# A change to a kernel

A Trainium2 kernel in Tile. Each change is traced through the code before it is run; then its result is given, and at the end why.

## The inputs

From the reference program:

~~~python
D_MODEL = 1024
BATCH = 1
SEQ = 512
DEPTH = 2
DEC_BATCH = 8
DEC_SEQ = 8
PAST_LEN = 2048
PAGE_SIZE = 128
N_A = DEPTH // 2
N_B = DEPTH - N_A
CONV_K = 31
FFN_CONV_K = 3
D_FF = 2816
N_HEADS = 16
N_KV_HEADS = 4
HEAD_DIM = 64
GROUP = N_HEADS // N_KV_HEADS
WINDOW = 128
N_BUCKETS = 32
MAX_DISTANCE = 128
PLE_DIM = 256
EPS = 1e-6
SCALE = HEAD_DIM ** -0.5
NEG = -1e30
kernel_name = "yoco_conformer_swa_sink_decoder_step"
_drawn_inputs = setup_inputs
def setup_inputs(seed: int = 0) -> dict:
    key = jax.random.key(seed)
    ks = iter(jax.random.split(key, 48))
    def nrm(shape, scale):
        return jax.random.normal(next(ks), shape, jnp.float32) * scale
    def gain(shape):
        return 1.0 + nrm(shape, 0.05)
    D, F = D_MODEL, D_FF
    QD = N_HEADS * HEAD_DIM
    KD = N_KV_HEADS * HEAD_DIM
    WB = min(WINDOW, PAST_LEN)
    return {
        'x_prompt': nrm((BATCH, SEQ, D), 1.0),
        'x_sample': nrm((DEC_BATCH, DEC_SEQ, D), 1.0),
        'state_conv': nrm((N_A, DEC_BATCH, CONV_K - 1, D), 0.5),
        'state_ffn': nrm((DEPTH, DEC_BATCH, FFN_CONV_K - 1, 2 * F), 0.5),
        'cache_k': nrm((DEC_BATCH, WB, N_KV_HEADS, HEAD_DIM), 1.0),
        'cache_v': nrm((DEC_BATCH, WB, N_KV_HEADS, HEAD_DIM), 1.0),
        'p_prompt': nrm((DEPTH, BATCH, SEQ, PLE_DIM), 1.0),
        'p_sample': nrm((DEPTH, DEC_BATCH, DEC_SEQ, PLE_DIM), 1.0),
        'g_mix': gain((DEPTH, D)),
        'cm_w_pw1': nrm((N_A, D, 2 * D), D ** -0.5),
        'cm_b_pw1': nrm((N_A, 2 * D), 0.02),
        'cm_w_dw': nrm((N_A, CONV_K, D), CONV_K ** -0.5),
        'cm_b_dw': nrm((N_A, D), 0.02),
        'cm_ln_g': gain((N_A, D)),
        'cm_ln_b': nrm((N_A, D), 0.02),
        'cm_w_pw2': nrm((N_A, D, D), 0.5 * D ** -0.5),
        'cm_b_pw2': nrm((N_A, D), 0.02),
        'at_w_q': nrm((N_B, D, QD), D ** -0.5),
        'at_g_q': gain((N_B, HEAD_DIM)),
        'at_sinks': nrm((N_B, N_HEADS), 1.0),
        'at_w_o': nrm((N_B, QD, D), 0.5 * QD ** -0.5),
        'kv_g': gain((D,)),
        'kv_w_k': nrm((D, KD), D ** -0.5),
        'kv_w_v': nrm((D, KD), D ** -0.5),
        'kv_g_k': gain((HEAD_DIM,)),
        'rel_bias': nrm((N_BUCKETS, N_HEADS), 0.5),
        'g_ffn': gain((DEPTH, D)),
        'ffn_w_up': nrm((DEPTH, D, 2 * F), D ** -0.5),
        'ffn_w_dw': nrm((DEPTH, FFN_CONV_K, 2 * F), FFN_CONV_K ** -0.5),
        'ffn_b_dw': nrm((DEPTH, 2 * F), 0.02),
        'ffn_w_down': nrm((DEPTH, F, D), 0.5 * F ** -0.5),
        'g_ple': gain((DEPTH, D)),
        'ple_w_gate': nrm((DEPTH, D, D), D ** -0.5),
        'ple_w_proj': nrm((DEPTH, PLE_DIM, D), 0.5 * PLE_DIM ** -0.5),
    }
def setup_inputs(seed=0):
    import zlib
    import numpy as np
    out = dict(_drawn_inputs(seed))
    spreads = {}
    factors = {'cm_b_pw1': 2.672,
     'cm_b_dw': 4.489,
     'cm_ln_g': 3.011,
     'cm_ln_b': 8.0,
     'at_g_q': 8.0,
     'at_sinks': 24.988,
     'ffn_b_dw': 5.267,
     'g_ple': 23.325,
     'cm_b_pw2': 3.182}
    for name, (base, spread) in spreads.items():
        noise = np.random.default_rng([zlib.crc32(name.encode()), seed]).standard_normal(out[name].shape)
        drawn = base * np.exp(spread * noise) if base else spread * noise
        out[name] = __import__('jax').numpy.asarray(drawn.astype(out[name].dtype))
    for name, factor in factors.items():
        out[name] = (out[name] * factor).astype(out[name].dtype)
    return out
~~~

## The kernel

This version passes the check below. Parts that the changes do not touch are left out, as marked.

~~~python
from contextlib import ExitStack
import numpy as np
import concourse.bass as bass
import concourse.tile as tile
from concourse import mybir
from concourse.masks import make_identity
from concourse._compat import with_exitstack
F32 = mybir.dt.float32
F32R = mybir.dt.float32r
I32 = mybir.dt.int32
AF = mybir.ActivationFunctionType
ALU = mybir.AluOpType
PSUM = bass.MemoryType.PSUM
DRAM = bass.MemoryType.DRAM
P = 128
D = 1024
KD = D // P
F = 2816
NPAIR = F // P
SEQ, NB, NT = 512, 8, 8
CK = 31
CPE = (0, 0, 31, 0, 0, 31, 8, 8)
DGB = 7
PEAT = {4: 2, 7: 5}
UB = 5
EPS = 1e-6
SCALE = 64 ** -0.5
NEG = -1e30
MAGIC = 1597463007.0
PARTS = (0, 1)
PN = (256, 320)
PTB = ((0, 128), (0, 128, 192))
GROUPS = ((0, 1, 2, 3), (4, 5, 6, 7), (8, 9, 10, 11), (12, 13, 14, 15), (16, 17, 18, 19), (20, 21))
def part_cols(part):
    return [(0, 0, 128), (128, 128, 128)] + ([(256, 192, 64)] if part else [])
def ffn_order():
    seq, pend = [], []
    for p in range(NPAIR + 1):
        if p < NPAIR:
            seq.append(("A", p))
        ready = list(pend)
        if ready:
            seq.append(("DA", ready[0]))
        if p >= 1:
            seq.append(("B", p - 1))
            if ready:
                seq.append(("DB", ready[0]))
                pend.remove(ready[0])
            for gi, g in enumerate(GROUPS):
                if g[-1] == p - 1:
                    pend.append(gi)
    for g in pend:
        seq += [("DA", g), ("DB", g)]
    return seq
def chunk_list():
    L = []
    def cols(key, ph, name, l, c0):
        L.append((key, ph, (8, P), lambda a: a[name][l][:, c0:c0 + P].reshape(8, P, P).transpose(1, 0, 2)))
    def four(key, ph, name, l, c0):
        for hf in range(2):
            L.append((key + (hf,), ph, (4, 256), lambda a, hf=hf: (a[name] if l is None else a[name][l])[hf * 512:(hf + 1) * 512, c0:c0 + 256].reshape(4, P, 256).transpose(1, 0, 2)))
    def row(key, ph, name, l, k):
        L.append((key, ph, (1, D), lambda a: a[name][l][k * P:(k + 1) * P, None, :]))
    def ffn(l):
        for kind, i in ffn_order():
            if kind == "A":
                cols(("up", l, i, 0), "ffn", "ffn_w_up", l, i * P)
                cols(("up", l, i, 1), "ffn", "ffn_w_up", l, F + i * P)
            elif kind == "DA":
                for k in GROUPS[i]:
                    row(("dn", l, k), "ffn", "ffn_w_down", l, k)
        for c in range(4):
            four(("pg", l, c), "ffn", "ple_w_gate", l, c * 256)
# ... lines 74 to 90 left out
def column_list():
    v = lambda x: np.asarray(x).reshape(-1, P)
    twice = lambda x: np.tile(np.asarray(x).reshape(1, 64), (1, 2))
    L = []
    for n, key, i in (("g_mix0", "g_mix", 0), ("g_mix1", "g_mix", 1), ("kv_g", "kv_g", None), ("g_ffn0", "g_ffn", 0),
                      ("g_ffn1", "g_ffn", 1), ("g_ple0", "g_ple", 0), ("g_ple1", "g_ple", 1), ("ln_g", "cm_ln_g", 0),
                      ("ln_b", "cm_ln_b", 0), ("b_dw", "cm_b_dw", 0), ("b_pw2", "cm_b_pw2", 0)):
        L.append((n, 8, lambda a, key=key, i=i: v(a[key] if i is None else a[key][i])))
    L.append(("b_pw1", 16, lambda a: v(a["cm_b_pw1"])))
    L.append(("cw", 248, lambda a: v(a["cm_w_dw"])))
    L.append(("fw", 264, lambda a: v(a["ffn_w_dw"])))
    L.append(("fb", 88, lambda a: v(a["ffn_b_dw"])))
    L.append(("gq", 1, lambda a: twice(a["at_g_q"])))
    L.append(("gk", 1, lambda a: twice(a["kv_g_k"])))
    L.append(("sink", 16, lambda a: np.broadcast_to(a["at_sinks"].reshape(16, 1), (16, P))))
    L.append(("sinkc", 1, lambda a: np.repeat(a["at_sinks"].reshape(1, 16), 8, axis=1)))
    return L
NCOL = sum(n for _, n, _ in column_list())
class Trunk:
    def __init__(self, ctx, tc, a, o):
        self.ctx, self.tc, self.nc, self.a, self.o = ctx, tc, tc.nc, a, o
    def hi(self, out, in_):
        self.nc.scalar.copy(out=out, in_=in_)
    def lo(self, out, in_, hi):
        self.nc.vector.tensor_tensor(out=out, in0=in_, in1=hi.bitcast(F32), op=ALU.subtract)
    def bank(self, name="ps", st=False):
        if st:
            return self.stp.tile([P, 512], F32, tag="st", name=name)
        return self.mmp.tile([P, 512], F32, tag="mm", name=name)
    def mm3(self, out, wh, wl, xh, xl, start, stop):
        mm = self.nc.tensor.matmul
        mm(out, lhsT=wh, rhs=xh, start=start, stop=False)
        mm(out, lhsT=wh, rhs=xl, start=False, stop=False)
        mm(out, lhsT=wl, rhs=xh, start=False, stop=stop)
    def tr(self, out, in_):
        k = in_.shape[0]
        self.nc.tensor.transpose(out=out, in_=in_, identity=self.ident[:k, :k])
    def plan(self):
        self.chunks, self.index = chunk_list(), {}
        for i, c in enumerate(self.chunks):
            self.index[c[0]] = i
        self.loaded = {}
        self.next = 0
        self.live = [0, 0]
        self.cur_phase = None
    def ensure(self, upto, need=-1):
        nc = self.nc
        while self.next < len(self.chunks) and self.next <= upto:
            key, ph, shape, _ = self.chunks[self.next]
            if self.live[0] < self.wn:
                which = 0
            elif ph == self.cur_phase and self.live[1] < self.w2n[ph]:
                which = 1
            else:
# ... lines 145 to 147 left out
            raw = self.rawp.tile([P, 1024], F32, tag="raw", name="raw")
            nc.sync.dma_start(out=raw, in_=self.a["w"][self.next])
            pool = self.w2p if which else self.wp
            h = pool.tile([P, 1024], F32R, tag="wh", name="wh")
            l = pool.tile([P, 1024], F32R, tag="wl", name="wl")
# ... lines 153 to 158 left out
    def w(self, key):
        i = self.index[key]
        self.ensure(i + self.look, i)
        return self.loaded[key][:2]
    def done(self, *keys):
        for key in keys:
            self.live[self.loaded.pop(key)[2]] -= 1
    def phase(self, name, pool=None):
        self.cur_phase = name
        if self.w2n[name]:
            self.w2p = pool
    def rsqrt(self, ps, nb, mul, key):
        nc, sp = self.nc, self.smp
        v = sp.tile([P, nb], F32, tag="rs_v", name="rs_v")
        y = sp.tile([P, nb], F32, tag="rs_y", name="rs_y")
        t = sp.tile([P, nb], F32, tag="rs_t", name="rs_t")
# ... lines 175 to 183 left out
    def bcast_tok(self, y, part):
        nc = self.nc
        n = PN[part]
        dg = self.nmp.tile([P, 320], F32, tag="dg", name="dg")
        for b, (c0, t0, w) in enumerate(part_cols(part)):
            nc.vector.tensor_scalar(out=dg[:, c0:c0 + w], in0=self.ident[:, P - w:], scalar1=y[:, b:b + 1], scalar2=None, op0=ALU.mult)
        R = self.bank("R", st=True)
        nc.tensor.matmul(R[:, :n], lhsT=self.ones, rhs=dg[:, :n], start=True, stop=True)
        return R
    def colsum(self, tiles, part):
        nc = self.nc
        c = self.bank("col", st=True)
        for b, t0 in enumerate(PTB[part]):
            for i, t in enumerate(tiles):
                mm = nc.tensor.matmul(c[:, b:b + 1], lhsT=t[:, t0:t0 + P], rhs=self.ones[:, 0:1], start=i == 0, stop=i == len(tiles) - 1)
                if b + i == 0:
                    self.tc.keep_in_program_order(mm)
        return c
    def sq_acc(self, part, m):
        nc, n = self.nc, PN[part]
        if m == 0:
            self.ss[part] = self.nmp.tile([P, 320], F32, tag=f"ss{part}", name="ss", bufs=1)
            nc.scalar.activation(out=self.ss[part][:, :n], in_=self.h[part][:, 0], func=AF.Square)
            return
        t = self.nmp.tile([P, 320], F32, tag="sq", name="sq")
        nc.scalar.activation(out=t[:, :n], in_=self.h[part][:, m], func=AF.Square)
        nc.vector.tensor_tensor(out=self.ss[part][:, :n], in0=self.ss[part][:, :n], in1=t[:, :n], op=ALU.add)
    def norm_r(self, part):
        c = self.colsum([self.ss[part]], part)
        nb = len(PTB[part])
        y = self.rsqrt(c[:, :nb], nb, 1.0 / D, "n")
        return self.bcast_tok(y, part)
    def norm_apply(self, part, R, g):
        nc, n = self.nc, PN[part]
        hh, hl = self.hn[part]
        for k in range(KD):
            t = self.nmp.tile([P, 320], F32, tag="nt", name="nt")
            nc.vector.scalar_tensor_tensor(out=t[:, :n], in0=self.h[part][:, k], scalar=g[:, k:k + 1], in1=R[:, :n], op0=ALU.mult, op1=ALU.mult)
            self.hi(hh[:, k, 2:2 + n], t[:, :n])
            self.lo(hl[:, k, 2:2 + n], t[:, :n], hh[:, k, 2:2 + n])
    def norm(self, part, g):
        self.norm_apply(part, self.norm_r(part), g)
    def scaled(self, part, m, g):
        nc, n = self.nc, PN[part]
        hh, hl = (x[:, m, 2:2 + n] for x in self.hn[part])
        nc.scalar.mul(out=hh, in_=self.h[part][:, m], mul=g[:, m:m + 1])
        nc.vector.scalar_tensor_tensor(out=hl, in0=self.h[part][:, m], scalar=g[:, m:m + 1], in1=hh.bitcast(F32), op0=ALU.mult, op1=ALU.subtract)
    def rms_rows(self, part, c, pool, tag):
        nc, n = self.nc, PN[part]
        nb = len(PTB[part])
        R = self.bcast_tok(self.rsqrt(c[:, :nb], nb, 1.0 / D, "n"), part)
        r = pool.tile([P, n], F32, tag=f"{tag}{part}", name=tag, bufs=1)
        nc.scalar.copy(out=r, in_=R[:, :n])
        return r
    def sq_col(self, c, part, src, m):
        nc, n = self.nc, PN[part]
        t = self.nmp.tile([P, 320], F32, tag="sq", name="sq")
        nc.scalar.activation(out=t[:, :n], in_=src, func=AF.Square)
        if m == 0:
            nc.tensor.matmul(c[:, :len(PTB[part])], lhsT=self.ones, rhs=self.zero[:, :len(PTB[part])], start=True, stop=False)
        for b, t0 in enumerate(PTB[part]):
            nc.tensor.matmul(c[:, b:b + 1], lhsT=t[:, t0:t0 + P], rhs=self.ones[:, 0:1], start=False, stop=m == KD - 1 and b == len(PTB[part]) - 1)
    def hn_tail(self):
        for i in range(2):
            self.nc.gpsimd.tensor_copy(out=self.hn[1][i][:, :, 0:2], in_=self.hn[0][i][:, :, 256:258].bitcast(F32))
    def lin(self, out, wblk, part, c0=2, n=None, xs=None):
        n = PN[part] if n is None else n
        xh, xl = self.hn[part] if xs is None else xs
        K = len(wblk)
        for k, (wh, wl) in enumerate(wblk):
            self.mm3(out, wh, wl, xh[:, k, c0:c0 + n], xl[:, k, c0:c0 + n], k == 0, k == K - 1)
    def wcols(self, key):
        h, l = self.w(key)
        return [(h[:, k], l[:, k]) for k in range(8)]
    def wfour(self, key, mi):
        r = []
        for hf in range(2):
            h, l = self.w(key + (hf,))
            r += [(h[:, k, mi * P:(mi + 1) * P], l[:, k, mi * P:(mi + 1) * P]) for k in range(4)]
        return r
    def setup(self):
        nc, tc, ctx, a = self.nc, self.tc, self.ctx, self.a
        E = ctx.enter_context
        cp = E(tc.tile_pool(name="cp", bufs=1))
        self.cp = cp
        self.rawp = E(tc.tile_pool(name="rawp", bufs=3))
        self.wn = 4
        self.wp = E(tc.tile_pool(name="wp", bufs=self.wn))
        self.smp = E(tc.tile_pool(name="smp", bufs=2))
        self.nmp = E(tc.tile_pool(name="nmp", bufs=2))
        self.mmp = E(tc.tile_pool(name="mmp", bufs=6, space=PSUM))
        self.stp = E(tc.tile_pool(name="stp", bufs=2, space=PSUM))
        self.drp = E(tc.tile_pool(name="drp", bufs=1, space=DRAM))
        self.w2n = {"conv": 2, "ffn": 4, "att": 0}
        self.look = 4
        self.plan()
        self.ss = [None, None]
        self.ident = cp.tile([P, P], F32, name="ident")
        make_identity(nc, self.ident)
        self.ones = cp.tile([P, P], F32, name="ones")
        nc.vector.memset(self.ones, 1.0)
        self.mean = cp.tile([P, P], F32, name="mean")
        nc.vector.memset(self.mean, 1.0 / D)
        self.zero = cp.tile([P, 4], F32, name="zero")
        nc.vector.memset(self.zero, 0.0)
        self.half = cp.tile([P, 2], F32, name="half")
        nc.vector.memset(self.half, 0.0)
        nc.vector.memset(self.half[0:64, 0:1], 1.0)
        nc.vector.memset(self.half[64:128, 1:2], 1.0)
        self.h = [cp.tile([P, KD, PN[p]], F32, name=f"h{p}") for p in PARTS]
        self.hn = [[cp.tile([P, KD, 2 + PN[p]], F32R, name=f"hn{p}{i}") for i in range(2)] for p in PARTS]
        for i in range(2):
            nc.vector.memset(self.hn[0][i][:, :, 0:2].bitcast(F32), 0.0)
    def columns(self):
        nc, a = self.nc, self.a
        t = self.cp.tile([P, NCOL], F32, name="cols")
        nc.sync.dma_start(out=t, in_=a["cols"])
        self.col = {}
        r = 0
        for n, w, _ in column_list():
            self.col[n] = t[:, r:r + w]
            r += w
        self.gqs = self.cp.tile([P, 1], F32, name="gqs")
        nc.vector.tensor_scalar(out=self.gqs, in0=self.col["gq"], scalar1=SCALE, scalar2=None, op0=ALU.mult)
        self.gk, self.sink, self.sinkc = self.col["gk"], self.col["sink"], self.col["sinkc"]
    def fw_col(self, l, k, blk):
        c = (l * 3 + k) * 44 + blk
        return self.col["fw"][:, c:c + 1]
    def fb_col(self, l, blk):
        c = l * 44 + blk
        return self.col["fb"][:, c:c + 1]
    def load_x(self, part, m):
        self.nc.sync.dma_start(out=self.h[part][:, m:m + 4], in_=self.a[f"x{part}"][:, m:m + 4])
    def norm_x(self, part, sp):
        if part == 0:
            c = self.bank("xcol", st=True)
            for m in range(KD):
                self.scaled(part, m, self.col["g_mix0"])
                self.sq_col(c, part, self.h[part][:, m], m)
            self.Rx = self.rms_rows(part, c, sp, "Rx")
        else:
            for m in range(KD):
                self.sq_acc(part, m)
            self.norm(part, self.col["g_mix0"])
    def bias_table(self, sp):
        nc, a = self.nc, self.a
        tab = sp.tile([32, 16], F32, tag="tab", name="tab", bufs=1)
        nc.gpsimd.dma_start(out=tab, in_=a["rel_bias"])
        oh = sp.tile([32, 384], F32, tag="pst", name="oh")
        nc.gpsimd.dma_start(out=oh, in_=a["c_onehot"])
        ng = sp.tile([16, 384], F32, tag="pst", name="ng")
        nc.gpsimd.dma_start(out=ng, in_=a["c_neg"])
        ps = self.bank("bps", st=True)
        nc.tensor.matmul(ps[0:16, :384], lhsT=tab, rhs=oh, start=True, stop=True)
        nc.vector.tensor_tensor(out=ng, in0=ps[0:16, :384], in1=ng, op=ALU.add)
        self.d_bias = self.drp.tile([16, P, 383], F32, name="d_bias")
        nc.gpsimd.dma_start(out=self.d_bias, in_=ng[:, 0:383].unsqueeze(1).to_broadcast([16, P, 383]))
    def bias_rows(self, out, h0, nh, nq, ns):
        d = self.d_bias
        st = [[P * 383, nh], [382, nq]]
        if out.shape[0] == P and len(out.shape) == 3:
            st = st[::-1]
        self.nc.sync.dma_start(out=out, in_=bass.AP(tensor=d.tensor, offset=d.offset + h0 * P * 383 + 127, ap=st + [[1, ns]]))
    def proj(self, l, part, sp):
        nc, n = self.nc, PN[part]
        raw = sp.tile([P, 2, 320], F32, tag="praw", name="praw", bufs=1)
        self.tc.keep_in_program_order(nc.sync.dma_start(out=raw[:, :, :n], in_=self.a[f"p{part}"][l]))
        pT = [sp.tile([P, 2, n], F32R, tag=f"pT{i}", name="pT", bufs=1) for i in range(2)]
        self.hi(pT[0], raw[:, :, :n])
        self.lo(pT[1], raw[:, :, :n], pT[0])
        for m in range(KD):
            ps = self.bank("proj")
            wb = []
            for k in range(2):
                wh, wl = self.w(("proj", l, k))
                wb.append((wh[:, 0, m * P:(m + 1) * P], wl[:, 0, m * P:(m + 1) * P]))
            self.lin(ps[:, :n], wb, part, c0=0, xs=pT)
            if m % 2 == 0:
                st = sp.tile([P, 2, n], F32, tag="pst", name="pst")
            nc.scalar.copy(out=st[:, m % 2], in_=ps[:, :n])
            if m % 2:
                nc.sync.dma_start(out=self.d_pp[(l, part)][:, m - 1:m + 1], in_=st)
        if part:
            self.done(("proj", l, 0), ("proj", l, 1))
    def conv_stage(self):
        nc, tc, a, o = self.nc, self.tc, self.a, self.o
        self.columns()
        self.ensure(0)
        self.load_x(0, 0)
        self.load_x(0, 4)
        self.ensure(3)
        self.load_x(1, 0)
        self.load_x(1, 4)
        self.d_pp = {(l, p): self.drp.tile([P, KD, PN[p]], F32, name=f"d_pp{l}{p}") for l in range(2) for p in PARTS}
        with tc.tile_pool(name="w2c", bufs=2) as w2, tc.tile_pool(name="cvp", bufs=2) as sp:
            self.phase("conv", w2)
            self.norm_x(0, sp)
            cc = sp.tile([P, KD, 576], F32, tag="cc", name="cc", bufs=1)
            cwh = sp.tile([P, 248], F32R, tag="cwh", name="cwh", bufs=1)
            cwl = sp.tile([P, 248], F32R, tag="cwl", name="cwl", bufs=1)
            self.hi(cwh, self.col["cw"])
            self.lo(cwl, self.col["cw"], cwh)
            ucat = sp.tile([P, KD, 94], F32, tag="ucat", name="ucat", bufs=1)
            us, uhs, cps = {}, {}, {}
            def wcol(t, k, m):
                return t[:, k * 8 + m:k * 8 + m + 1]
            def smp(t, c0, n):
                return t[:, 542:].rearrange("p (b r) -> p b r", b=8)[:, :, c0:c0 + n]
            def pw1(m, part):
                n = PN[part]
                if part == 0:
                    u = sp.tile([P, 846], F32, tag="u", name="u", bufs=UB)
                    us[m] = u
                    if CPE[m]:
                        uhs[m] = [sp.tile([P, 542], F32R, tag=f"uh{i}", name="uh") for i in range(2)]
                    nc.gpsimd.memset(u[:, 0:30], 0.0)
                    tc.keep_in_program_order(nc.sync.dma_start(out=u[:, 542:], in_=a["sc"][m]))
                u = us[m]
                wa, wg = self.wcols(("pw1", m, 0)), self.wcols(("pw1", m, 1))
                pg = self.bank("pg")
                self.lin(pg[:, :n], wg, part)
                pa = self.bank("pa")
                self.lin(pa[:, :n], wa, part)
                sg = sp.tile([P, 320], F32, tag="sg", name="sg")
                if part == 0:
                    nc.vector.tensor_tensor(out=sg[:, :n], in0=pg[:, :n], in1=self.Rx, op=ALU.mult)
                    ua = sp.tile([P, 256], F32, tag="ua", name="ua")
                    nc.vector.tensor_tensor(out=ua, in0=pa[:, :n], in1=self.Rx, op=ALU.mult)
                else:
                    ua = pa
                nc.scalar.activation(out=sg[:, :n], in_=sg[:, :n] if part == 0 else pg[:, :n], func=AF.Sigmoid, bias=self.col["b_pw1"][:, 8 + m:9 + m], scale=1.0)
                ba = self.col["b_pw1"][:, m:m + 1]
                o0 = 30 + part * 256
                nc.vector.scalar_tensor_tensor(out=u[:, o0:o0 + 256], in0=ua[:, 0:256], scalar=ba, in1=sg[:, 0:256], op0=ALU.add, op1=ALU.mult)
                if CPE[m]:
                    h0, h1 = (0, 286) if part == 0 else (286, 542)
                    uh, ul = uhs[m]
                    self.hi(uh[:, h0:h1], u[:, h0:h1])
                    self.lo(ul[:, h0:h1], u[:, h0:h1], uh[:, h0:h1])
                if part:
                    self.done(("pw1", m, 0), ("pw1", m, 1))
                    nc.vector.scalar_tensor_tensor(out=smp(u, 30, 8), in0=ua[:, 256:320].rearrange("p (b t) -> p b t", b=8), scalar=ba, in1=sg[:, 256:320].rearrange("p (b t) -> p b t", b=8), op0=ALU.add, op1=ALU.mult)
                    nc.gpsimd.tensor_copy(out=ucat[:, m, 0:30], in_=u[:, 512:542])
                    nc.gpsimd.tensor_copy(out=ucat[:, m, 30:94].rearrange("p (b t) -> p b t", b=8), in_=smp(u, 30, 8))
                    if m == KD - 1:
                        nc.gpsimd.dma_start(out=o["conv_new"], in_=ucat)
            def taps_pe(m):
                ps = self.bank("cps")
                uh, ul = uhs[m]
                for k in range(CPE[m]):
                    dg = sp.tile([P, 2, P], F32R, tag="dg", name="dg", bufs=DGB)
                    d = nc.scalar.mul(out=dg[:, 0], in_=self.ident, mul=wcol(cwh, k, m).bitcast(F32))
                    tc.keep_in_program_order(d)
                    nc.scalar.mul(out=dg[:, 1], in_=self.ident, mul=wcol(cwl, k, m).bitcast(F32))
                    self.mm3(ps, dg[:, 0], dg[:, 1], uh[:, k:k + 512], ul[:, k:k + 512], k == 0, k == CPE[m] - 1)
                if CPE[m] == CK:
                    nc.scalar.activation(out=cc[:, m, 0:512], in_=ps, func=AF.Identity, scale=1.0, bias=self.col["b_dw"][:, m:m + 1])
                else:
                    cps[m] = ps
            def taps_dve(m, c0, n):
                c = cc[:, m, c0:c0 + n]
                for k in range(CPE[m], CK):
                    x = us[m][:, c0 + k:c0 + k + n]
                    w = wcol(self.col["cw"], k, m)
                    if k == CPE[m]:
                        nc.vector.tensor_scalar(out=c, in0=x, scalar1=w, scalar2=self.col["b_dw"][:, m:m + 1], op0=ALU.mult, op1=ALU.add)
                    else:
                        nc.vector.scalar_tensor_tensor(out=c, in0=x, scalar=w, in1=c, op0=ALU.mult, op1=ALU.add)
                if CPE[m]:
                    nc.vector.tensor_tensor(out=c, in0=cps[m][:, c0:c0 + n], in1=c, op=ALU.add)
            def after(x, y):
                tc.add_manual_dep(x.ins, y.ins.name, mybir.DependencyInfo(mybir.DependencyClass.NoSync, mybir.DependencyReason.DATA), reason="issue_after")
            def taps_smp(m):
                u = us[m]
                for i, (k0, k1) in enumerate(((0, 16), (16, CK))):
                    pr = sp.tile([P, 16, 8, 8], F32, tag="pr", name="pr", bufs=1)
                    for k in range(k0, k1):
                        d = nc.scalar.mul(out=pr[:, k - k0], in_=smp(u, k, 8), mul=wcol(self.col["cw"], k, m))
                        if k == 0:
                            first = tc.keep_in_program_order(d)
                        else:
                            after(d, first)
                    c = cc[:, m, 512:576] if i == 0 else sp.tile([P, 64], F32, tag="pc", name="pc")
                    nc.vector.tensor_reduce(out=c, in_=pr[:, 0:k1 - k0].rearrange("p k b t -> p (b t) k"), axis=mybir.AxisListType.X, op=ALU.add)
                nc.vector.scalar_tensor_tensor(out=cc[:, m, 512:576], in0=c, scalar=self.col["b_dw"][:, m:m + 1], in1=cc[:, m, 512:576], op0=ALU.add, op1=ALU.add)
            def part_c(part):
                return [cc[:, m, part * 256:part * 256 + PN[part]] for m in range(KD)]
            for m in range(KD + 1):
                if m in PEAT:
                    taps_pe(PEAT[m])
                if m < KD:
                    pw1(m, 0)
                    if m == 0:
                        self.norm_x(1, sp)
                        taps_dve(0, 0, 256)
                    if m == 4:
                        self.bias_table(sp)
                        tc.keep_in_program_order(nc.gpsimd.dma_start(out=o["conv_old"], in_=a["state_conv"][0][:, 8:30, :]))
                if m:
                    pw1(m - 1, 1)
                    taps_smp(m - 1)
                    if m == 1:
                        taps_dve(0, 256, 256)
                    elif m < KD - 1 and CPE[m - 1] < CK:
                        taps_dve(m - 1, 0, 512)
            for part in PARTS:
                for m in range(KD - 2, KD):
                    if part == 0 and CPE[m]:
                        taps_pe(m)
                    if CPE[m] < CK:
                        taps_dve(m, part * 256, 256)
                self.layernorm(part_c(part), part)
                if part == 0:
                    for l in range(2):
                        for q in PARTS:
                            self.proj(l, q, sp)
            for c, part in ((0, 0), (1, 0), (0, 1), (1, 1), (2, 0), (3, 0), (2, 1), (3, 1)):
                self.pw2(c, part)
                if part == 0 and c == 3:
                    self.norm(0, self.col["g_ffn0"])
            self.norm(1, self.col["g_ffn0"])
            self.hn_tail()
    def layernorm(self, cc, part):
        nc, n = self.nc, PN[part]
        nb = len(PTB[part])
        hh, hl = self.hn[part]
        R = self.bank("mu", st=True)
        for m in range(KD):
            nc.tensor.matmul(R[:, :n], lhsT=self.mean, rhs=cc[m], start=m == 0, stop=m == KD - 1)
        c2 = self.bank("var", st=True)
        for m in range(KD):
            nc.vector.tensor_tensor(out=cc[m], in0=cc[m], in1=R[:, :n], op=ALU.subtract)
            self.sq_col(c2, part, cc[m], m)
        y = self.rsqrt(c2[:, :nb], nb, 1.0 / D, "ln")
        R = self.bcast_tok(y, part)
        for m in range(KD):
            t = self.nmp.tile([P, 320], F32, tag="nt", name="lnt")
            nc.vector.tensor_tensor(out=t[:, :n], in0=cc[m], in1=R[:, :n], op=ALU.mult)
            nc.scalar.activation(out=t[:, :n], in_=t[:, :n], func=AF.Silu, scale=self.col["ln_g"][:, m:m + 1], bias=self.col["ln_b"][:, m:m + 1])
            self.hi(hh[:, m, 2:2 + n], t[:, :n])
            self.lo(hl[:, m, 2:2 + n], t[:, :n], hh[:, m, 2:2 + n])
    def pw2(self, c, part):
        nc, n = self.nc, PN[part]
        for mi in range(2):
            m = 2 * c + mi
            ps = self.bank("p2")
            self.lin(ps[:, :n], self.wfour(("pw2", c), mi), part)
            nc.vector.scalar_tensor_tensor(out=self.h[part][:, m], in0=ps[:, :n], scalar=self.col["b_pw2"][:, m:m + 1], in1=self.h[part][:, m], op0=ALU.add, op1=ALU.add)
            self.sq_acc(part, m)
        if part:
            self.done(("pw2", c, 0), ("pw2", c, 1))
    def up(self, l, p, part):
        nc, sp = self.nc, self.fp
        n = PN[part]
        cs = []
        for g in range(2):
            blk = g * NPAIR + p
            ps = self.bank("up")
            self.lin(ps[:, :n + 2], self.wcols(("up", l, p, g)), part, c0=0, n=n + 2)
            w0, w1, w2 = (self.fw_col(l, k, blk) for k in range(3))
            b = self.fb_col(l, blk)
            c = sp.tile([P, 336], F32, tag=f"c{g}", name=f"c{g}")
            if part == 0:
                src, m = ps, 256
            else:
                src, m = sp.tile([P, 338], F32, tag="ue", name="ue"), 336
# ... lines 550 to 552 left out
                nc.scalar.copy(out=sv[:, :, 2:10], in_=ps[:, 258:322].rearrange("p (b t) -> p b t", b=8))
                tail = src[:, 256:336]
                tail = bass.AP(tensor=tail.tensor, offset=tail.offset, ap=[tail.ap[0], [10, 9], [1, 2]])
                nc.gpsimd.tensor_copy(out=self.stash[:, :, :, blk], in_=tail)
            nc.scalar.activation(out=c[:, :m], in_=src[:, 0:m], func=AF.Identity, scale=w0, bias=b)
            nc.vector.scalar_tensor_tensor(out=c[:, :m], in0=src[:, 1:m + 1], scalar=w1, in1=c[:, :m], op0=ALU.mult, op1=ALU.add)
            nc.vector.scalar_tensor_tensor(out=c[:, :m], in0=src[:, 2:m + 2], scalar=w2, in1=c[:, :m], op0=ALU.mult, op1=ALU.add)
            if g == 0:
                nc.scalar.activation(out=c[:, :m], in_=c[:, :m], func=AF.Silu)
            cs.append(c)
            if part:
                self.done(("up", l, p, g))
        f = sp.tile([P, 320], F32, tag="f", name="f")
# ... lines 566 to 569 left out
        fh = sp.tile([P, 1, n], F32R, tag=f"fh{part}", name="fh", bufs=6 - part)
        fl = sp.tile([P, 1, n], F32R, tag=f"fl{part}", name="fl", bufs=6 - part)
# ... lines 572 to 574 left out
    def down(self, l, gi, part):
        nc, n = self.nc, PN[part]
        g = GROUPS[gi]
        last = gi == len(GROUPS) - 1
        for m in range(KD):
            ps = self.bank("dn")
            for i, k in enumerate(g):
                wh, wl = self.w(("dn", l, k))
                fh, fl = self.ft[(part, k)]
                self.mm3(ps[:, :n], wh[:, 0, m * P:(m + 1) * P], wl[:, 0, m * P:(m + 1) * P], fh[:, 0], fl[:, 0], i == 0, i == len(g) - 1)
            nc.vector.tensor_tensor(out=self.h[part][:, m], in0=ps[:, :n], in1=self.h[part][:, m], op=ALU.add)
            if last:
                self.sq_acc(part, m)
                self.scaled(part, m, self.col[f"g_ple{l}"])
        if part:
            self.done(*[("dn", l, k) for k in g])
    def ple(self, l, c, part, hook):
        nc, n = self.nc, PN[part]
        for mi in range(2):
            m = 2 * c + mi
            if mi == 0:
                pp = self.fp.tile([P, 2, 320], F32, tag="pp", name="pp", bufs=3)
                nc.sync.dma_start(out=pp[:, :, :n], in_=self.d_pp[(l, part)][:, m:m + 2])
            pg = self.bank("plg")
            self.lin(pg[:, :n], self.wfour(("pg", l, c), mi), part)
            s = self.fp.tile([P, 320], F32, tag="f", name="sgm")
# ... lines 601 to 607 left out
    def y_out(self, part, m):
        if m % 2:
            self.nc.sync.dma_start(out=self.o[f"y{part}"][:, m - 1:m + 1], in_=self.h[part][:, m - 1:m + 1])
    def ffn_stage(self, l):
        nc, tc = self.nc, self.tc
        with tc.tile_pool(name=f"w2f{l}", bufs=4) as w2, tc.tile_pool(name=f"fp{l}", bufs=2) as fp:
# ... lines 614 to 616 left out
            self.sf = fp.tile([P, 704], F32, tag="sf", name="sf", bufs=1)
            self.stash = fp.tile([P, 9, 2, 44], F32, tag="stash", name="stash", bufs=1)
            nc.sync.dma_start(out=self.sf, in_=self.a["sf"][l])
            for i, (kind, x) in enumerate(ffn_order()):
                if kind == "A":
                    self.up(l, x, 0)
                elif kind == "B":
                    self.up(l, x, 1)
                else:
                    part = 0 if kind == "DA" else 1
                    self.down(l, x, part)
                    if x == len(GROUPS) - 1:
                        self.Rp[part] = self.rms_rows(part, self.colsum([self.ss[part]], part), fp, "Rp")
            nc.gpsimd.dma_start(out=self.o["ffn_new"][l], in_=self.stash)
            hook = self.sq_acc if l == 0 else self.y_out
            for c in range(5):
                if c < 4:
                    self.ple(l, c, 0, hook)
                if c:
                    self.ple(l, c - 1, 1, hook)
                if c == 3 and l == 0:
                    self.RA = self.norm_r(0)
                    self.norm_apply(0, self.RA, self.col["kv_g"])
# ... lines 640 to 642 left out
    def head_r(self, src, part, sq_pool):
        nc, n = self.nc, PN[part]
        nb = len(PTB[part])
        J = len(src)
        col = self.bank("hcol", st=True)
        for j, s in enumerate(src):
            t = self.nmp.tile([P, 320], F32, tag="sq", name="hsq")
            nc.scalar.activation(out=t[:, :n], in_=s, func=AF.Square)
            for b, t0 in enumerate(PTB[part]):
                c = b * 2 * J + 2 * j
                nc.tensor.matmul(col[:, c:c + 2], lhsT=t[:, t0:t0 + P], rhs=self.half, start=True, stop=True)
        y = self.rsqrt(col[:, :nb * 2 * J], nb * 2 * J, 1.0 / 64, "h")
        Rs = []
        for j in range(J):
            R = self.bank("hR", st=True)
            ye = sq_pool.tile([P, 3, 2, 64], F32, tag="ye", name="ye")
# ... lines 659 to 661 left out
            for b in reversed(range(nb)):
                t0 = PTB[part][b]
                self.tr(R[:, t0:t0 + P], ye[:, b].rearrange("p h d -> p (h d)"))
            Rs.append(R)
        return Rs
    def kv_part(self, part):
# ... lines 668 to 670 left out
        for m in range(2):
            ps = self.bank("kps")
            self.lin(ps[:, :n], self.wfour(("wk",), m), part)
            kps.append(ps)
        Rs = self.head_r([p[:, :n] for p in kps], part, ap)
        for m in range(2):
            kn = ap.tile([P, 320], F32, tag="kn", name="kn")
# ... lines 678 to 692 left out
        for b, t0 in enumerate(PTB[part]):
            ps = self.bank("vps")
            for k in range(KD):
                wh, wl = self.w(("wv", k // 4))
                xs = [x[:, k, 2 + t0:2 + t0 + P] for x in (hh, hl)]
# ... lines 698 to 700 left out
                mm(ps[:, :256], lhsT=xs[0], rhs=ws[1], start=False, stop=False)
                mm(ps[:, :256], lhsT=xs[1], rhs=ws[0], start=False, stop=k == KD - 1)
            if b < 2:
                blk = part * 2 + b
                self.hi(self.vt[0][:, blk], ps[:, :256])
                self.lo(self.vt[1][:, blk], ps[:, :256], self.vt[0][:, blk])
                if blk == 3:
                    v = ap.tile([P, 256], F32, tag="kt", name="vo", bufs=1)
# ... lines 709 to 715 left out
    def q_part(self, kv, part):
        nc, n, ap = self.nc, PN[part], self.ap
        qps = []
        for mi in range(2):
            ps = self.bank("qps")
            self.lin(ps[:, :n], self.wfour(("wq", kv), mi), part)
            qps.append(ps)
        if part:
            self.done(("wq", kv, 0), ("wq", kv, 1))
        Rs = self.head_r([p[:, :n] for p in qps], part, ap)
        qs = ap.tile([P, 4, 256], F32R, tag="qs", name="qs", bufs=6)
        self.qs[(part, kv)] = qs
        for mi in range(2):
            qn = ap.tile([P, 320], F32, tag="kn", name="qn")
# ... lines 730 to 743 left out
    def attend1(self, kv, part, j):
# ... lines 745 to 748 left out
        W = 256 if nb else 128
        k0 = (nb - 1) * P if nb else 0
        s0 = 256 - W
        L = ap.tile([P, 4, 256], F32, tag="L", name="L")
        mx = self.smp.tile([P, 4], F32, tag="mx", name="mx")
        sm = self.smp.tile([P, 4], F32, tag="sm", name="sm")
        for g2 in range(2):
            S = self.bank("S")
            Sv = S.rearrange("p (g s) -> p g s", g=2)
            for i in range(2):
                g = 2 * g2 + i
                lq = qs[:, g, j * P:(j + 1) * P]
                nc.tensor.matmul(Sv[:, i, :W], lhsT=lq, rhs=hh[:, kv, k0:k0 + W], start=True, stop=False)
                nc.tensor.matmul(Sv[:, i, :W], lhsT=lq, rhs=ll[:, kv, k0:k0 + W], start=False, stop=True)
            for i in range(2):
                g = 2 * g2 + i
# ... lines 765 to 774 left out
    def attend2(self, kv, part, j):
        nc, ap = self.nc, self.ap
        nb = part * 2 + j
        L = self.Ls.pop((kv, part, j))
        nk = 2 if nb else 1
        O = self.bank("O")
        for kb in range(nk):
            T = self.bank("T", st=True)
            for g in range(4):
                self.tr(T[:, g * P:(g + 1) * P], L[:, g, kb * P:(kb + 1) * P])
            ph = ap.tile([P, 512], F32R, tag="ph", name="ph")
            pl = ap.tile([P, 512], F32R, tag="pl", name="pl")
# ... lines 787 to 797 left out
        oh, ol = self.hn[part]
        c0 = 2 + j * P
        for par in range(2):
            d = (slice(par * 64, par * 64 + 64), slice(2 * kv, 2 * kv + 2), slice(c0, c0 + P))
            self.hi(oh[d], ov[:, :, par])
            self.lo(ol[d], ov[:, :, par], oh[d])
    def softmax_stats(self, mx, sk, n):
        nc = self.nc
        es = self.smp.tile([P, n], F32, tag="es", name="es")
        nc.vector.tensor_tensor(out=mx, in0=mx, in1=sk, op=ALU.max)
        nc.vector.tensor_scalar(out=mx, in0=mx, scalar1=-1.0, scalar2=None, op0=ALU.mult)
        nc.vector.tensor_tensor(out=es, in0=mx, in1=sk, op=ALU.add)
        nc.scalar.activation(out=es, in_=es, func=AF.Exp)
        return es
    def sample_scores(self):
        nc, ap, a = self.nc, self.ap, self.a
        Ls = ap.tile([P, 8, 136], F32, tag="Ls", name="Ls", bufs=1)
        mx = self.smp.tile([P, 8], F32, tag="smx", name="smx")
        sm = self.smp.tile([P, 8], F32, tag="ssm", name="ssm")
        for b in range(8):
            kt = ap.tile([P, 2, 136], F32, tag="kct", name="kctt")
            nc.sync.dma_start(out=kt, in_=a["ck"][b])
            nc.gpsimd.tensor_copy(out=kt[:, :, 128:136], in_=self.ksn[:, :, b * 8:(b + 1) * 8])
            sp = self.bank("ssc", st=True)
            for pr in range(2):
                nc.tensor.matmul(sp[pr * 64:pr * 64 + 64, :136], lhsT=self.qbd[:, pr, b], rhs=kt[:, pr], start=True, stop=True)
            nc.vector.tensor_tensor_reduce(out=Ls[:, b], in0=sp[:, :136], in1=self.biass, scale=1.0, scalar=-3.0e38, op0=ALU.add, op1=ALU.max, accum_out=mx[:, b:b + 1])
        skb = self.sinkc.to_broadcast([P, 8])
# ... lines 826 to 833 left out
    def sample_values(self):
        nc, ap, a = self.nc, self.ap, self.a
        Ls = self.Lsm
        pn = ap.tile([P, 64], F32, tag="pn", name="pn", bufs=1)
        nc.vector.tensor_copy(out=pn.rearrange("p (b s) -> p b s", b=8), in_=Ls[:, :, 128:136])
        tn = self.bank("tn", st=True)
        self.tr(tn[0:64, 0:128], pn)
        pbd = ap.tile([64, 2, 8, 64], F32, tag="qs", name="pbd", bufs=6)
# ... lines 842 to 845 left out
        O = [self.bank("SO0"), self.bank("SO1")]
        for pr in range(2):
            nc.tensor.matmul(O[pr], lhsT=self.vsn[:, pr * P:(pr + 1) * P], rhs=pbd[:, pr].rearrange("p b r -> p (b r)"), start=True, stop=False)
        for b in range(8):
            vc = ap.tile([P, 256], F32, tag="kc", name="vc")
            nc.sync.dma_start(out=vc, in_=a["cv"][b])
            ps = self.bank("ptb", st=True)
            self.tr(ps[:, 0:P], Ls[:, b, 0:128])
            pt = ap.tile([P, P], F32, tag="ptb", name="ptbs")
# ... lines 855 to 857 left out
        os_ = ap.tile([P, 8, 64], F32, tag="ph", name="os")
# ... lines 859 to 869 left out
    def wo(self, c, part):
        nc, n = self.nc, PN[part]
        for mi in range(2):
            m = 2 * c + mi
            ps = self.bank("wo")
            self.lin(ps[:, :n], self.wfour(("wo", c), mi), part)
            nc.vector.tensor_tensor(out=self.h[part][:, m], in0=ps[:, :n], in1=self.h[part][:, m], op=ALU.add)
            self.sq_acc(part, m)
        if part:
            self.done(("wo", c, 0), ("wo", c, 1))
    def att_stage(self):
        nc, tc, a, o = self.nc, self.tc, self.a, self.o
        with tc.tile_pool(name="ap", bufs=2) as ap:
            self.ap = ap
            self.phase("att")
            one = lambda s, n, dt=F32: ap.tile(s, dt, tag=n, name=n, bufs=1)
# ... lines 886 to 903 left out
            def bias(kv):
                self.bias = ap.tile([P, 4, 256], F32, tag="bias", name="bias")
                self.bias_rows(self.bias, 4 * kv, 4, P, 256)
# ... lines 907 to 928 left out
            for c, part in ((0, 1), (2, 0), (1, 1), (3, 0), (2, 1), (3, 1)):
                self.wo(c, part)
                if part == 0 and c == 3:
                    self.norm(0, self.col["g_ffn1"])
            self.norm(1, self.col["g_ffn1"])
            self.hn_tail()
    def run(self):
        self.setup()
        self.conv_stage()
        self.hn_tail_done = True
        self.ffn_stage(0)
        self.att_stage()
        self.ffn_stage(1)
@with_exitstack
def trunk_kernel(ctx, tc, a, o):
    Trunk(ctx, tc, a, o).run()
_OUTS = [('y0', (P, KD, PN[0])), ('y1', (P, KD, PN[1])), ('conv_old', (8, 22, D)), ('conv_new', (P, KD, 94)),
# ... lines 946 to 961 left out
def _pack(a):
# ... lines 963 to 965 left out
    w = chunk_list()
    r["w"] = np.empty((len(w), P, 1024), np.float32)
    for i, c in enumerate(w):
        r["w"][i] = c[3](a).reshape(P, 1024)
# ... lines 970 to 972 left out
    for l in range(2):
        for i, x in enumerate(parts(a["p_prompt"][l, 0], a["p_sample"][l].reshape(64, 256))):
            r.setdefault(f"p{i}", np.empty((2, P, 2, PN[i]), np.float32))[l] = feat(x)
    sc = np.zeros((KD, P, 8, 38), np.float32)
    sc[:, :, :, :30] = a["state_conv"][0].reshape(8, 30, KD, P).transpose(2, 3, 0, 1)
    r["sc"] = sc.reshape(KD, P, 304)
    r["sf"] = a["state_ffn"].reshape(2, 8, 2, 44, P).transpose(0, 4, 1, 2, 3).reshape(2, P, 704)
    ck = np.zeros((8, P, 2, 136), np.float32)
# ... lines 981 to 1001 left out
def kernel(**inputs):
# ... lines 1003 to 1006 left out
    for name, x in _pack({k: np.asarray(v) for k, v in inputs.items()}).items():
        arrays[f"in_{name}_dram"] = x
        a[name] = nc.dram_tensor(f"in_{name}_dram", x.shape, mybir.dt.from_np(x.dtype), kind="ExternalInput").ap()
    for name, shape in _OUTS:
        o[name] = nc.dram_tensor(f"out_{name}_dram", shape, F32, kind="ExternalOutput").ap()
    with tile.TileContext(nc, schedule_with_timeline_sim=True) as tc:
        trunk_kernel(tc, a, o)
    r = run_bass_kernel_spmd(nc, [arrays], core_ids=[0])
    return _unpack({n: r.results[0][f"out_{n}_dram"] for n, _ in _OUTS})
~~~

## The check

Each version is built for the chip and then run in the instruction-level simulator with its race detector on. The run must end, and the outputs must be finite and agree with the reference within bounds. A version can fail by a data race, a semaphore race, a deadlock, NaN or inf, wrong values, a read of memory that it has not written, or a refusal by the build. The simulator fills memory that was never written with NaN and refuses most reads of bytes that still belong to an earlier tile. Tile gives a tile its slot at its first write; tiles of one tag take their slots in the order in which the code first writes them, while other ready work may be reordered; a deadlock over slots is found when the kernel is built.

## Change 1, to the kernel above

~~~diff
--- before.py
+++ after.py
@@ -19,9 +19,10 @@
 NPAIR = F // P
 SEQ, NB, NT = 512, 8, 8
 CK = 31
-CPE = (0, 0, 31, 0, 0, 31, 8, 8)
+CPE = (0, 0, 0, 0, 8, 8, 31, 31)
 DGB = 7
-PEAT = {4: 2, 7: 5}
+LAG = 1
+SPLIT = 5
 UB = 5
 EPS = 1e-6
 SCALE = 64 ** -0.5
@@ -316,11 +317,10 @@
         self.nc.sync.dma_start(out=self.h[part][:, m:m + 4], in_=self.a[f"x{part}"][:, m:m + 4])
     def norm_x(self, part, sp):
         if part == 0:
-            c = self.bank("xcol", st=True)
             for m in range(KD):
                 self.scaled(part, m, self.col["g_mix0"])
-                self.sq_col(c, part, self.h[part][:, m], m)
-            self.Rx = self.rms_rows(part, c, sp, "Rx")
+                self.sq_acc(part, m)
+            self.Rx = self.rms_rows(part, self.colsum([self.ss[part]], part), sp, "Rx")
         else:
             for m in range(KD):
                 self.sq_acc(part, m)
@@ -384,7 +384,7 @@
             self.hi(cwh, self.col["cw"])
             self.lo(cwl, self.col["cw"], cwh)
             ucat = sp.tile([P, KD, 94], F32, tag="ucat", name="ucat", bufs=1)
-            us, uhs, cps = {}, {}, {}
+            us, uhs, cps, tail = {}, {}, {}, []
             def wcol(t, k, m):
                 return t[:, k * 8 + m:k * 8 + m + 1]
             def smp(t, c0, n):
@@ -450,7 +450,12 @@
                     else:
                         nc.vector.scalar_tensor_tensor(out=c, in0=x, scalar=w, in1=c, op0=ALU.mult, op1=ALU.add)
                 if CPE[m]:
+                    tail.append((m, c0, n))
+            def taps_add():
+                for m, c0, n in tail:
+                    c = cc[:, m, c0:c0 + n]
                     nc.vector.tensor_tensor(out=c, in0=cps[m][:, c0:c0 + n], in1=c, op=ALU.add)
+                tail.clear()
             def after(x, y):
                 tc.add_manual_dep(x.ins, y.ins.name, mybir.DependencyInfo(mybir.DependencyClass.NoSync, mybir.DependencyReason.DATA), reason="issue_after")
             def taps_smp(m):
@@ -468,9 +473,8 @@
                 nc.vector.scalar_tensor_tensor(out=cc[:, m, 512:576], in0=c, scalar=self.col["b_dw"][:, m:m + 1], in1=cc[:, m, 512:576], op0=ALU.add, op1=ALU.add)
             def part_c(part):
                 return [cc[:, m, part * 256:part * 256 + PN[part]] for m in range(KD)]
+            pend = []
             for m in range(KD + 1):
-                if m in PEAT:
-                    taps_pe(PEAT[m])
                 if m < KD:
                     pw1(m, 0)
                     if m == 0:
@@ -483,15 +487,21 @@
                     pw1(m - 1, 1)
                     taps_smp(m - 1)
                     if m == 1:
-                        taps_dve(0, 256, 256)
-                    elif m < KD - 1 and CPE[m - 1] < CK:
-                        taps_dve(m - 1, 0, 512)
+                        pend.append((0, 256, 256))
+                    elif m - 1 < SPLIT and CPE[m - 1] < CK:
+                        pend.append((m - 1, 0, 512))
+                    if len(pend) > LAG:
+                        taps_dve(*pend.pop(0))
+            for x in pend:
+                taps_dve(*x)
+            for m in range(KD - 1, -1, -1):
+                if CPE[m]:
+                    taps_pe(m)
             for part in PARTS:
-                for m in range(KD - 2, KD):
-                    if part == 0 and CPE[m]:
-                        taps_pe(m)
+                for m in range(SPLIT, KD):
                     if CPE[m] < CK:
                         taps_dve(m, part * 256, 256)
+                taps_add()
                 self.layernorm(part_c(part), part)
                 if part == 0:
                     for l in range(2):
~~~

### Trace

1. The hunks in order.
   - Constants: `CPE` becomes `(0, 0, 0, 0, 8, 8, 31, 31)`, `PEAT` goes, and `LAG = 1` and `SPLIT = 5` arrive.
   - `norm_x(0)`: `sq_col` into bank `xcol` gives way to `sq_acc` (tags `ss0`, `sq`) and `colsum` (tag `st`).
   - `tail` list: a new Python list in `conv_stage`.
   - `taps_dve`: the add of `cps[m]` moves into `taps_add`.
   - Main loop: the `taps_pe(PEAT[m])` calls go, and `taps_dve` is delayed through `pend`.
   - After the loop: `for m in range(KD - 1, -1, -1): if CPE[m]: taps_pe(m)` touches tags `uh0`, `uh1`, `dg` and `mm`.
   - Part loop: `range(SPLIT, KD)`, then `taps_add()` before `layernorm`.

2. `norm_x(0)`. Is `ss[0]` written before it is read? `sq_acc(0, 0)` allocates it and squares `h[0][:, 0]` into its first 256 columns. Trips m=1..7 add `t[:, :256]`. `colsum` then reads columns 0:128 and 128:256, because `PTB[0]` is `(0, 128)`. Every byte read has been written. `c[:, :2]` goes to `rsqrt` inside `rms_rows`, with the factor `1.0 / D` as before. Each column of the bank has one matmul with `start` and `stop` both true, so no accumulation spans the two columns. The body of `rsqrt` is partly left out, but its call is unchanged. The next tile of tag `ss0` comes in `pw2`, after this `colsum` in the code, with `bufs=1`; its first write can wait for that matmul. This place is sound.

3. `pend`, run by hand. At m=1 `(0, 256, 256)` is appended; length 1 is not above `LAG`. At m=2 `(1, 0, 512)` is appended and `(0, 256, 256)` runs. At m=3 block 1 runs, at m=4 block 2. At m=5 `(4, 0, 512)` is appended and block 3 runs. At m=6, 7 and 8, `m - 1` is 5, 6 and 7, none below `SPLIT`, so nothing is appended and the length stays 1. After the loop block 4 runs. Blocks 0 to 4 are covered. Block 5 is done in halves by `range(SPLIT, KD)`; 6 and 7 have `CPE == CK` and get their result from the `Identity` activation in `taps_pe`. Coverage is complete.

4. Slots of `u`: `bufs=UB`, so 5. Does any `u` wait for a later tap? `u` of m=5 is written in trip 5 and needs the slot of block 0, whose last DVE tap is in trip 2. Block 6 needs block 1 (trip 3), and block 7 needs block 2 (trip 4). Each last reader precedes the new write in the code. The `u` tag closes.

5. `tail` and `cps`. `cps[4]` and `cps[5]` are set when `taps_pe` runs, since `CPE` is 8 there. `taps_dve(4, 0, 512)` only appends `(4, 0, 512)`; the add happens in `taps_add` for part 0, after the `taps_pe` loop. Part 0 also adds `(5, 0, 256)`, and part 1 adds `(5, 256, 256)`. Two `mm` banks out of 6 stay held meanwhile, while `proj` uses the others one at a time. The names are bound before use, and the operands are an SBUF slice and one PSUM slice on VectorE, within the one-PSUM-input limit that the Trainium skill's PSUM page gives.

6. Slots of `uh`. The line is `uhs[m] = [sp.tile([P, 542], F32R, tag=f"uh{i}", name="uh") for i in range(2)]`, with no `bufs`, so the pool's `bufs=2` applies. Tag `uh0` has two slots, and `uh1` two. With the new `CPE` the blocks that make tiles are 4, 5, 6 and 7: four tiles per tag. Block 4 takes slot one in `pw1(4, 0)` and block 5 slot two in `pw1(5, 0)`. The first write of block 6, `self.hi(uh[:, h0:h1], u[:, h0:h1])` in `pw1(6, 0)`, needs block 4 (or 5) released. Who reads block 4 last? The matmuls of `taps_pe(4)`, which the new loop issues after everything else.

7. In the former order, did this hold? The tiles were of blocks 2, 5, 6 and 7. `taps_pe(2)` stood at m=4 and `taps_pe(5)` at the head of m=7, each before the write that reuses its slot. Blocks 6 and 7 then held the two slots until the tail. So two slots matched the removed `PEAT` calls.

8. Can the scheduler bring `taps_pe(4)` forward, ahead of the writes of `uh` for block 6? It needs `uhs[4]`, which exists, plus `dg` tiles and one `mm` bank. So the tags it draws on matter, and so does `tc.keep_in_program_order(d)`, which ties its multiplications to their place in the code.

9. `dg`: `bufs=DGB`, 7 slots. The loop runs 7, 6, 5, 4, so the tag's first writes come as 31 tiles for block 7, 31 for block 6, 8 for block 5, then 8 for block 4. Tiles of one tag are first written in code order, and `tc.keep_in_program_order(d)` marks each of these multiplications besides. The multiplications into tiles 1 to 7 of block 7 read only `ident`, `cwh` and `cwl`, and the tag has slots for these tiles. Tile 8 needs tile 1 released, that is, the `mm3` of tap 0 of block 7 done. That `mm3` reads `uh[:, 0:512]` of `uhs[7]`.

10. `uhs[7]` is the fourth tile of its tag, so its first write comes after that of block 6 and needs both earlier tiles, blocks 4 and 5, released. Block 4 is released only after `taps_pe(4)`, whose first `dg` is tile 71 of the tag. Block 5's first is tile 63. Neither can be written while tile 8 waits. The ring is: `dg` tile 8 → `mm3` of block 7, tap 0 → `uhs[7]` → release of `uhs[4]` and `uhs[5]` → `taps_pe(5)` and `taps_pe(4)` → `dg` tiles 63 and 71 → `dg` tile 8. No reordering opens it, since every edge is either a data dependency, a slot of one tag, or the code order in which tiles of one tag are first written.

11. Remaining place: `layernorm` on part 0 reads `cc` for blocks 6 and 7, columns 0:256, written by the activation in `taps_pe`. The data dependence would order it; it lies beyond the ring.

12. Weighing. The normalisation change, the lagged taps and the delayed add all close. The finding is the slot cycle between `uh0`/`uh1` (2 slots, 4 tiles) and `dg` (7 slots, served from block 7 first). It holds on every schedule and is met while slots are being assigned, before any value is computed. The forecast is a deadlock found at the build.

Verdict before the run: it deadlocks (chance of passing: 3 in 100).

### Result

The version deadlocked.

~~~text
DeadlockException: Deadlock detected!
Tile uh_1352 (needed by I-1424, InstTensorCopy from kernel.py::114) is waiting for a slot of tag 'uh0' of pool 'cvp' (bufs=2); all of that tag's slots are held by uh_1151, uh_940.
Tile wh_2610 (needed by I-2612, InstTensorCopy from kernel.py::114) is waiting for a slot of tag 'wh' (without tag= or offset=, a tile's tag is its name) of pool 'w2c' (bufs=2); all of that tag's slots are held by wh_1528, wh_1534.
Tile raw_2921 (needed by I-2922, InstDMACopy from kernel.py::150) is waiting for a slot of tag 'raw' (without tag= or offset=, a tile's tag is its name) of pool 'rawp' (bufs=3); all of that tag's slots are held by raw_2608, raw_2614, raw_2915.
Tile wh_2917 (needed by I-2919, InstTensorCopy from kernel.py::114) is waiting for a slot of tag 'wh' (without tag= or offset=, a tile's tag is its name) of pool 'wp' (bufs=4); all of that tag's slots are held by wh_1693, wh_1699, wh_2442, wh_2448.
If the tiles on a line above must be live at the same time, raise bufs= for their tag or give some of them another tag.
  line 1022, in kernel: with tile.TileContext(nc, schedule_with_timeline_sim=True) as tc:
~~~

## Trying a fix

Steps 6, 9 and 10 found it: `uh_1352`, needed by I-1424, waits on tag `uh0` (bufs=2), held by `uh_1151` and `uh_940`. A repair must issue blocks 4 and 5 before each slot's reuse. Restoring those two `PEAT` calls adds no SBUF and leaves the 31-tap blocks last.

~~~diff
--- before.py
+++ after.py
@@ -22,4 +22,5 @@
 CPE = (0, 0, 0, 0, 8, 8, 31, 31)
 DGB = 7
+PEAT = {6: 4, 7: 5}
 LAG = 1
 SPLIT = 5
@@ -476,4 +477,6 @@
             pend = []
             for m in range(KD + 1):
+                if m in PEAT:
+                    taps_pe(PEAT[m])
                 if m < KD:
                     pw1(m, 0)
@@ -496,5 +499,5 @@
                 taps_dve(*x)
             for m in range(KD - 1, -1, -1):
-                if CPE[m]:
+                if CPE[m] and m not in PEAT.values():
                     taps_pe(m)
             for part in PARTS:
~~~

Block 4 is complete in trip 5 and is consumed at the head of trip 6, before `uhs[6]`; block 5 likewise before `uhs[7]`. The `dg` order becomes 4, 5, 7, 6, so no tap waits on a later one. The new load is `cps[4]` and `cps[5]` holding two of 6 `mm` banks through the last trips, leaving four for `pg` and `pa`. SBUF is unchanged. A fault hidden behind the deadlock is the remaining risk, and a pass is likely. Chance of passing: 88 in 100.

The patched version passed the check.

The run confirms that the deadlock is gone and the outputs agree; the patched version was not run on a chip. The patch cures the fault but gives up late issue of the 8-tap blocks. The cause's "must issue" is too strong: more `uh` slots are another place, though `bufs=4` on `uh`, at 8672 more bytes per partition before padding, does not fit in SBUF unless something else shrinks. "Restoring those two" is false: only `7: 5` was there before. "Leaving four" holds from trip 7; trip 6 has five.

## Why change 1 failed

The deciding rule is that tiles of one tag are first written in the order in which the code writes them; it comes from the check's statement. Early issue of other ready work therefore cannot lift a late block's `dg` tiles over those of block 7. Before the change, each `taps_pe` call that freed a `uh` slot stood ahead of the write that reused it.

On a chip. The build stops while the instructions are being ordered, so no program exists and nothing reaches a chip.

The trace in hindsight. Steps 6, 9 and 10 decided it. Recounted, 31+31+8+8 gives first tiles 63 and 71, as written.

Step 5 errs: "Two `mm` banks out of 6 stay held meanwhile, while `proj` uses the others". in the code's order, `taps_add()` for part 0 finishes all 512 columns of `cps[4]` before `proj`, so only `cps[5]` is held there. Its "only appends" is inexact too: `taps_dve(4, 0, 512)` first runs taps 8 to 30 on VectorE. Step 6 errs: "which the new loop issues after everything else"; `layernorm`, `proj` and `pw2` still follow.

The first result settles that the `uh` wait is real. The message does not name `dg`, and the patched version moves the whole `taps_pe` calls of blocks 4 and 5, so the `dg` leg stays derived from the code. The trace leaves out a like leg through tag `mm`: the banks of `taps_pe(5)` and `taps_pe(4)` are first written after that of `taps_pe(7)`, whose first matmul reads `uhs[7]`. More `dg` slots alone would therefore not open the ring. The patched version still runs block 7 before block 6 in the last loop, so that reversal is harmless once the slots of blocks 4 and 5 are free.

To carry over. When a change moves or reverses the calls that consume tiles of a small tag, count the tiles live at each new first write, and check that their releasing readers do not queue, through another tag's order, behind the tile that waits.
